# A change to a kernel

A Trainium2 kernel in raw Bass. Each change is traced through the code before it is run; then its result is given, and at the end why.

## The inputs

From the reference program:

~~~python
D_MODEL = 2048
BATCH = 1
SEQ = 256
DEPTH = 1
ATT_HEADS = 16
ATT_KV_HEADS = 2
HEAD_DIM = 64
ATT_WIDTH = ATT_HEADS * HEAD_DIM
KV_WIDTH = ATT_KV_HEADS * HEAD_DIM
GROUP = ATT_HEADS // ATT_KV_HEADS
WINDOW = 128
BLOCK = 128
ROT_DIM = HEAD_DIM // 4
ROPE_THETA = 500000.0
HG_HEADS = 8
HG_EXPAND = 128
HG_HEAD_V = 128
HG_F_WIDTH = HG_HEADS * HG_EXPAND
HG_V_WIDTH = HG_HEADS * HG_HEAD_V
CHUNK = 64
N_LB = DEPTH + 1
FFN_HIDDEN = ((8 * D_MODEL // 3 + 255) // 256) * 256
N_MOD = 6
IN_COLS = ATT_WIDTH + 2 * KV_WIDTH + 2 * HG_F_WIDTH + 2 * HG_V_WIDTH + 2 * D_MODEL
EPS = 1e-6
PLE_DIM = 256
ATT_HEAD_DIM = 64
ATT_WIDTH_2 = D_MODEL // 2
ATT_HEADS_2 = ATT_WIDTH_2 // ATT_HEAD_DIM
BAND_CHUNKS = 9
MAX_REL_DIST = 256
GLA_HEADS = 4
GLA_WIDTH = D_MODEL // 2
GLA_DV = GLA_WIDTH // GLA_HEADS
GLA_KEY_WIDTH = GLA_WIDTH // 2
GLA_DK = GLA_KEY_WIDTH // GLA_HEADS
GLA_GATE_RANK = 16
GLA_GATE_TAU = 16.0
MIX_WIDTH = ATT_WIDTH_2 + GLA_WIDTH
D_FF = 5632
CONV_WIDTH = 3
def setup_inputs(seed=0):
    out = dict(first_inputs(seed))
    for name, value in second_inputs(seed + 1).items():
        if name != "x":
            out[name + "_2"] = value
    return out
def setup_inputs(seed=0):
    import zlib
    import numpy as np
    out = dict(_drawn_inputs(seed))
    spreads = {}
    factors = {'attn_sinks': 2.68,
     'hg_lower_bounds': 3.502,
     'gla_norm_w_2': 3.563,
     'b_ffn_conv_2': 4.668,
     'norm_ple_w_2': 27.221,
     'att_rel_bias_2': 3.854}
    for name, (base, spread) in spreads.items():
        noise = np.random.default_rng([zlib.crc32(name.encode()), seed]).standard_normal(out[name].shape)
        drawn = base * np.exp(spread * noise) if base else spread * noise
        out[name] = __import__('jax').numpy.asarray(drawn.astype(out[name].dtype))
    for name, factor in factors.items():
        out[name] = (out[name] * factor).astype(out[name].dtype)
    return out
~~~

## The kernel

This version passes the check below. Parts that the changes do not touch are left out, as marked.

~~~python
from contextlib import ExitStack, contextmanager
import numpy as np
import concourse.bass as bass
from concourse import mybir
from concourse.alu_op_type import AluOpType as ALU
ACT = mybir.ActivationFunctionType
AX_X = mybir.AxisListType.X
F32 = mybir.dt.float32
F32R = mybir.dt.float32r
I32 = mybir.dt.int32
P = 128
TOK = 256
TT = TOK // P
D = 2048
KD = D // P
COLS = 512
KU = 4
EPS = 1e-6
ATT_H, KV_H, HD = 16, 2, 64
# ... lines 20 to 22 left out
CHUNK = 64
# ... lines 24 to 35 left out
GLA_H, GLA_DV, GLA_DK = 4, 256, 128
GLA_W = GLA_H * GLA_DV
RANK = 16
# ... lines 39 to 49 left out
INV_FREQ = np.float32(ROPE_THETA) ** (-np.arange(0, 2 * ROT_HALF, 2, dtype=np.float32)
# ... lines 51 to 56 left out
    def __init__(self, plan, iters, groups, mod=None, quarters=False, pair0=0, tight=False):
# ... lines 58 to 116 left out
        plan.fill = [a + iters * b for a, b in zip(plan.fill, per)]
        self.q0, self.qper = list(plan.q), [0, 0]
        self.pair, self.use = [], []
# ... lines 120 to 125 left out
        plan.q = [a + iters * b for a, b in zip(plan.q, self.qper)]
# ... lines 127 to 132 left out
        at = self.split_at[j] + h
        after = self.split_turn
# ... lines 135 to 143 left out
        at = next(n for n, x in enumerate(self.items) if x[1:] == ("half", idx))
# ... lines 145 to 159 left out
    def done(self, i, g):
        g_, j, h, _ = self.halves[self.end[g] - 1]
        return 4 + self.split0 + i * self.split_turn + self.split_at[j] + h + 1
# ... lines 163 to 169 left out
        self.n, self.split, self.fill, self.q, self.mod_units = 0, 0, [0] * 4, [0, 0], 0
# ... lines 171 to 181 left out
        self.mix_in2 = Phase(self, 1, [full] * 8 + [None] + [full] * 4
                             + [half] * (D // COLS))
# ... lines 184 to 272 left out
    return {8: [(0, 3), (3, 6), (6, 8)], 4: [(0, 2), (2, 4)], 0: []}[n]
def bank_uses(plan):
    uses = [("c", (1, 0, 0, 0)), ("norm0", (2, 2, 2, 2)), ("cols", (1, 0, 0, 0)), ("bias", (1, 0, 0, 0)),
            ("ada", (4, 0, 0, 0)), ("first_kv", (0, 1, 0, 0)), ("first_qh", (0, 0, 1, 1))]
    for at in sorted(SIDE):
        uses += SIDE[at]
# ... lines 279 to 285 stand in the diff
        ("norm3", (2, 2, 2, 2)), ("up2_0", (FFN_PARTS[0][1],) * 4),
        ("up2_1", (FFN_PARTS[1][1],) * 4),
        ("norm4", (2, 2, 2, 2))]
UNCOUNTED = ("first_kv", "first_qh", "up1_0", "up1_1", "up2_0", "up2_1")
def bank_bases(plan):
    at, full, base, full_base = [0] * 4, [0] * 4, {}, {}
    for name, uses in bank_uses(plan):
        base[name], full_base[name] = tuple(at), tuple(full)
        at = [a + u for a, u in zip(at, uses)]
# ... lines 295 to 304 left out
def build_program(nc, a, out):
    plan = Plan()
    bank0, bank_full0 = bank_bases(plan)
    with ExitStack() as ctx:
        def sb(name, shape, dt=F32):
            return ctx.enter_context(nc.sbuf_tensor(name, shape, dt))
        sems = {}
        def sem(name):
            if name not in sems:
                sems[name] = ctx.enter_context(nc.semaphore(name))
            return sems[name]
        X0 = -(-nc.sbuf_base // 32) * 32
        x = sb("x", [P, TT, D])
        tokbuf = sb("tokbuf", [P, TT, D])
        h_both = sb("h_both", [P, 2, KD, TOK], F32R)
        h_hi, h_lo = h_both[:, 0, :, :], h_both[:, 1, :, :]
        raw = sb("raw", [P, 4, KU, COLS])
        w_hi = sb("w_hi", [P, 4, 2, COLS], F32R)
        w_lo = sb("w_lo", [P, 4, 2, COLS], F32R)
        GATE0 = -(-nc.sbuf_base // 32) * 32
        gate_row = sb("gate_row", [P, D])
        tmp = sb("tmp", [P, 2, 2, TOK])
        ident = sb("ident", [P, P])
        ones = sb("ones", [P, P])
        cols = sb("cols", [P, P])
        mod_cols = sb("mod_cols", [P, 5 * KD])
        a_cols = sb("a_cols", [P, 2, KD])
        conv_cols = sb("conv_cols", [P, 4, 2 * FFN // P])
        band = sb("band", [P, 3 * P])
        level_mask = sb("level_mask", [P, len(LEVELS), P])
        causal = sb("causal", [P, P])
        scan_keep = sb("scan_keep", [P, COLS])
# ... lines 337 to 342 stand in the diff
        gla_gain = sb("gla_gain", [P, GLA_DV])
        lb = sb("lb", [P, 6, HG_H])
        mx = sb("mx", [P, 2, 4, TT, 4])
        nmx = sb("nmx", [P, 2, 4, TT, 4])
        rsum = sb("rsum", [P, 2, 4, TT, 4])
        esink = sb("esink", [P, 4, TT, 4])
        den = sb("den", [P, 2, 4, TT, 4])
        rden = sb("rden", [P, 2, 4, TT, 4])
        hstat = sb("hstat", [P, 2, 2, 16])
        ends = sb("ends", [P, 2, 8, TOK // CHUNK])
# ... lines 353 to 402 left out
        junk = place("junk", 50, [P, D])
# ... lines 404 to 408 left out
        q2_t = place("q2_t", 0, [P, ATT_H // 2, TOK])
        k2_t = place("k2_t", 8, [P, ATT_H // 2, TOK])
        va = place("va", 16, [P, TT, A2])
# ... lines 412 to 414 left out
        qg = place("qg", 52, [P, GLA_H, TOK])
        kg = place("kg", 56, [P, GLA_H, TOK])
        w_up_g = place("w_up_g", 60, [RANK, GLA_H * GLA_DK])
        gate_lr = place("gate_lr", 62, [RANK, TOK])
        vg = place("vg", 24, [P, TT, A2])
# ... lines 420 to 434 left out
        part_sq = place("part_sq", 49, [P, 2, TT, D // COLS])
        part_sq4 = place("part_sq4", 59, [P, TT, D // COLS])
        out_row = place("out_row", 48, [P, D])
        pairs = ctx.enter_context(nc.psum_tensor("psum", [P, 4, COLS], F32))
        psum = [pairs[:, 2 * n:2 * n + 2, :] for n in range(2)]
        bank = ctx.enter_context(nc.psum_tensor("bank", [P, 4, COLS], F32))
# ... lines 441 to 446 left out
        split_hi, split_lo, w_used = sem("split_hi"), sem("split_lo"), sem("w_used")
        psum_free = [sem("psum_free0"), sem("psum_free1")]
        bank_full = [sem(f"bank_full{n}") for n in range(4)]
        bank_free = [sem(f"bank_free{n}") for n in range(4)]
# ... lines 451 to 463 left out
        def fill(name, b, k=0):
            return 1 + bank0[name][b] + k
        def filled(name, b, k=0):
            return bank_full0[name][b] + k + 1
        def emptied(name, b, k=0):
            return fill(name, b, k) + 1
# ... lines 470 to 548 left out
        def mod_pe(pe, ph, i, g, only=None):
# ... lines 550 to 560 left out
        def mod_dve(dve, ph, i, g, only=None):
# ... lines 562 to 586 left out
        def split_w_hi(act, ph, i, first, last):
            for idx in range(first, last):
                m, slot, inc, _, rs, h, full, ncol = ph.half(i, idx)
                act.wait_ge(raw_full[rs], full)
                act.wait_ge(w_used, m + 1)
                nc.scalar.activation(w_hi[:, slot, :, 0:ncol], raw[:, rs, 2 * h:2 * h + 2, 0:ncol],
                                     ACT.Copy).then_inc(split_hi, inc)
        def split_w_lo(dve, ph, i, first, last):
            for idx in range(first, last):
                m, slot, _, _, rs, h, full, ncol = ph.half(i, idx)
                for kind, turn, n, number, inc in ph.vector_items(i, idx):
                    if kind == "mod":
                        add_mod(dve, ph, turn, n, number, inc)
                        continue
                    dve.wait_ge(split_hi, m + 1)
                    nc.vector.tensor_tensor(w_lo[:, slot, :, 0:ncol],
                                            raw[:, rs, 2 * h:2 * h + 2, 0:ncol],
                                            w_hi[:, slot, :, 0:ncol].bitcast(F32),
                                            ALU.subtract).then_inc(split_lo, inc)
        def span(ph, g, final=False, part=None):
# ... lines 607 to 613 left out
        def products(pe, ph, i, g, hi, lo, k_first=0, transposed=False, ready=None,
                     hidden=None, part=None):
            ps = psum[ph.pair[g]]
            start, stop = (ph.end[g - 1] if g else 0), ph.end[g]
            part = part or (0, stop - start)
            if part[0] == 0:
                pe.wait_ge(psum_free[ph.pair[g]], ph.free(i, g))
            for idx in range(start + part[0], start + part[1]):
                _, slot, inc, m, _, _, _, ncol = ph.half(i, idx)
                pe.wait_ge(split_lo, 8 + m + 1)
                if hidden and hidden[2] == 0 and idx % 2 == 0:
                    pe.wait_ge(hidden[0], hidden[1] + ph.halves[idx][3] // 4)
                if ready:
                    tile_ready(pe, ready, (k_first + ph.halves[idx][3]) // 2)
                for kk in range(2):
                    k = k_first + ph.halves[idx][3] + kk
                    first = idx == start and kk == 0
                    last = idx == stop - 1 and kk == 1
                    wh, wl = w_hi[:, slot, kk, :], w_lo[:, slot, kk, :]
                    if not transposed:
                        for t in range(TT):
                            o = ps[:, t, 0:ncol]
                            xh, xl = hi[:, k, t * P:(t + 1) * P], lo[:, k, t * P:(t + 1) * P]
                            pe.matmul(o, xh, wh[:, 0:ncol], start=first, stop=False,
                                      skip_group_check=True)
                            pe.matmul(o, xh, wl[:, 0:ncol], start=False, stop=False,
                                      skip_group_check=True)
                            mm = pe.matmul(o, xl, wh[:, 0:ncol], start=False, stop=last,
                                           skip_group_check=True)
                    else:
                        for f in range(-(-ncol // P)):
                            n = min(P, ncol - f * P)
                            o = ps[0:n, f // 2, (f % 2) * TOK:(f % 2 + 1) * TOK]
                            fh, fl = wh[:, f * P:f * P + n], wl[:, f * P:f * P + n]
                            pe.matmul(o, fh, hi[:, k, :], start=first and f % 2 == 0, stop=False,
                                      skip_group_check=True)
                            pe.matmul(o, fh, lo[:, k, :], start=False, stop=False,
                                      skip_group_check=True)
                            mm = pe.matmul(o, fl, hi[:, k, :], start=False, stop=last,
                                           skip_group_check=True)
                mm.then_inc(w_used, inc)
# ... lines 655 to 770 left out
        def transpose_pair_pe(pe, stage, src, b, r=None, first=0):
            pe.wait_ge(bank_free[b % 4], fill(stage, b % 4, b // 4))
            for k in range(2):
                for t in range(TT):
                    o = bank[:, b % 4, (2 * k + t) * P:(2 * k + t + 1) * P]
                    tile = src[:, t, (first + 2 * b + k) * P:(first + 2 * b + k + 1) * P]
                    if r is None:
                        mm = pe.transpose(o, tile, ident[:])
                    else:
                        mm = pe.matmul(o, tile, diag[:, t, :], start=(k == 0 and t == 0),
                                       stop=(k == 1 and t == 1), skip_group_check=True)
            mm.then_inc(bank_full[b % 4], 1)
        def up_products(pe, ph, i, g, stage, ready=None, part=(0, 8)):
# ... lines 784 to 818 left out
        def normed_products(pe, ph, stage, r, transposed=False, up=None):
            for b in range(4):
                transpose_pair_pe(pe, stage, x, b, r)
            for h in range(KD // 2):
                if up:
                    up_products(pe, ph, 0, 0, up, ready=stage, part=(h, h + 1))
                else:
                    products(pe, ph, 0, 0, h_hi, h_lo, transposed=transposed, ready=stage, part=(h, h + 1))
                if h < 4:
                    transpose_pair_pe(pe, stage, x, 4 + h, r)
        def split_act(act, stage, hi, tiles, gain=None, shift=None, between=None, ahead=4):
            for b in range(tiles // 2):
                if between and b > ahead:
                    split_w_hi(act, between, 0, b - 1, b)
                if shift is not None:
                    act.wait_ge(sem(f"{stage}_scaled"), b + 1)
                    nc.scalar.activation(hi[:, 2 * b:2 * b + 2, :], tmp[:, b % 2, :, :], ACT.Copy
                                         ).then_inc(sem(f"{stage}_hi"), 1)
                    continue
                act.wait_ge(bank_full[b % 4], filled(stage, b % 4, b // 4))
                if gain is None:
                    nc.scalar.activation(hi[:, 2 * b:2 * b + 2, :],
                                         bank[:, b % 4, :].rearrange("p (k t) -> p k t", k=2),
                                         ACT.Copy).then_inc(sem(f"{stage}_hi"), 1)
                    continue
                for k in range(2):
                    f = 2 * b + k
                    nc.scalar.activation(hi[:, f, :], bank[:, b % 4, k * TOK:(k + 1) * TOK],
                                         ACT.Identity, scale=gain[:, f:f + 1]
                                         ).then_inc(sem(f"{stage}_hi"), 1)
            if between:
                split_w_hi(act, between, 0, 7, 8)
        def gained_pair_act(act, stage, b, gain):
            act.wait_ge(bank_full[b % 4], filled(stage, b % 4, b // 4))
            for k in range(2):
                f = 2 * b + k
                nc.scalar.activation(h_hi[:, f, :], bank[:, b % 4, k * TOK:(k + 1) * TOK], ACT.Identity,
                                     scale=gain[:, f:f + 1]).then_inc(sem(f"{stage}_hi"), 1)
        def gained_pair_dve(dve, stage, b, gain):
            dve.wait_ge(sem(f"{stage}_hi"), 2 * b + 2)
            for k in range(2):
                f = 2 * b + k
                ins = nc.vector.scalar_tensor_tensor(
                    h_lo[:, f, :], bank[:, b % 4, k * TOK:(k + 1) * TOK], gain[:, f:f + 1],
                    h_hi[:, f, :].bitcast(F32), ALU.mult, ALU.subtract)
            ins.then_inc(bank_free[b % 4], 1)
        def split_dve(dve, stage, hi, lo, tiles, gain=None, shift=None, between=None, ahead=4):
# ... lines 866 to 870 left out
            if shift is not None:
                for b in range(tiles // 2):
# ... lines 873 to 875 left out
                    for k in range(2):
                        f = 2 * b + k
                        ins = nc.vector.tensor_scalar(
                            tmp[:, b % 2, k, :], bank[:, b % 4, k * TOK:(k + 1) * TOK],
                            gain[:, f:f + 1], shift[:, f:f + 1], ALU.mult, ALU.add)
                    ins.then_inc(sem(f"{stage}_scaled"), 1)
# ... lines 882 to 889 left out
            for b in range(tiles // 2):
# ... lines 891 to 900 left out
                for k in range(2):
                    f = 2 * b + k
                    ins = nc.vector.scalar_tensor_tensor(
                        lo[:, f, :], bank[:, b % 4, k * TOK:(k + 1) * TOK], gain[:, f:f + 1],
                        hi[:, f, :].bitcast(F32), ALU.mult, ALU.subtract)
                ins.then_inc(bank_free[b % 4], 1)
            if between:
                split_w_lo(dve, between, 0, 7, 8)
        def tile_ready(pe, stage, b):
            if isinstance(stage, list):
                stage, b = stage[b]
            pe.wait_ge(bank_free[b % 4], emptied(stage, b % 4, b // 4))
        def squares_act(act, src):
            for t in range(TT):
                if t:
                    act.wait_ge(sem("squares"), t)
                nc.scalar.activation(junk0[:], src[:, t, :], ACT.Square,
                                     accum_out=stats[:, 0, t:t + 1]).then_inc(sem("squares"), 1)
        def rms_pool(pool, chain, r):
            pool.wait_ge(sem("squares"), 2 * (r + 1))
            chain(nc.gpsimd.tensor_scalar(stats[:, r, 2:4], stats[:, r, 0:2], 1.0 / D, EPS,
                                          ALU.mult, ALU.add))
            nc.gpsimd.tensor_tensor(stats[:, r, 2:4], stats[:, r, 2:4], minus_half[:, 0:2],
                                    ALU.pow).then_inc(sem("rms"), 1)
        def normed_dve(dve, r):
            dve.wait_ge(sem("rms"), r + 1)
            for t in range(TT):
                nc.vector.tensor_scalar(diag[:, t, :], ident[:], stats[:, r, 2 + t:3 + t], None,
                                        ALU.mult).then_inc(sem("normed"), 1)
        def part_squares_act(act, r, src, sums, c, second=None):
            for t in range(TT):
                if second and t:
                    act.wait_ge(second, 1)
                nc.scalar.activation(junk[:, t * COLS:(t + 1) * COLS], src(t), ACT.Square,
                                     accum_out=sums[:, t, c]).then_inc(sem(f"part_squares{r}"), 1)
                act.wait_ge(sem(f"part_squares{r}"), TT * PART[r] + t + 1)
            PART[r] += 1
        PART = [0] * 8
# ... lines 939 to 944 stand in the diff
                for t in range(TT):
                    part = slice(c * COLS, (c + 1) * COLS)
                    nc.vector.scalar_tensor_tensor(x[:, t, part], tokbuf[:, t, part], stats[:, r, 2 + t:3 + t],
                                                   x[:, t, part], ALU.mult, ALU.add
                                                   ).then_inc(sem("x_ready"), 1)
            part_sums_dve(dve, r + 1, part_sq[:, 1])
        def residual_squares_act(act, r):
            for c in range(D // COLS):
                for t in range(TT):
                    act.wait_ge(sem("x_ready"), 8 * (r // 2) + 2 * c + t + 1)
                    part = slice(c * COLS, (c + 1) * COLS)
                    nc.scalar.activation(junk[:, t * COLS:(t + 1) * COLS], x[:, t, part], ACT.Square,
                                         accum_out=part_sq[:, 1, t, c:c + 1]
                                         ).then_inc(sem(f"part_squares{r + 1}"), 1)
                    act.wait_ge(sem(f"part_squares{r + 1}"), TT * c + t + 1)
        def scores_pe(pe, r, b, q, k, k_tile):
            for hh in range(4):
# ... lines 962 to 965 left out
                pe.wait_ge(bank_free[hh], fill(f"attn{r}_s{b}", hh))
                pe.matmul(o[:, 0:P], q[rows_, h // 2, 0:P], kk[:, 0:P], start=True, stop=False,
                          skip_group_check=True)
                mm = pe.matmul(o[:, P:3 * P], q[rows_, h // 2, P:2 * P], kk, start=False, stop=True,
                               skip_group_check=True)
                mm.then_inc(bank_full[hh], 1)
# ... lines 972 to 974 left out
        def softmax_dve(dve, chain, r, b, s, mask):
            if r == 1:
                dve.wait_ge(sem("toep_masked"), 1)
            for hh in range(4):
                h = 4 * b + hh
                dve.wait_ge(bank_full[hh], filled(f"attn{r}_s{b}", hh))
                start = sinks[:, h:h + 1] if r == 0 else LOWEST
                for t, part in ((0, slice(0, P)), (1, slice(P, 3 * P))):
                    added = mask[:, part] if r == 0 else toep_back(h, (t + 1) * P)
                    ins = nc.vector.tensor_tensor_reduce(s[:, hh, part], bank[:, hh, part],
                                                         added, 1.0, start, ALU.add, ALU.max,
                                                         mx[:, r, b, t, hh:hh + 1])
                ins.then_inc(bank_free[hh], 1)
            dve.wait_ge(bank_free[3], emptied(f"attn{r}_s{b}", 3))
# ... lines 989 to 994 left out
        def softmax_act(act, r, b, s):
            act.wait_ge(sem(f"attn{r}_max"), b + 1)
            for hh in range(4):
                for t, part in ((0, slice(0, P)), (1, slice(P, 3 * P))):
                    nc.scalar.activation(s[:, hh, part], s[:, hh, part], ACT.Exp,
                                         bias=nmx[:, r, b, t, hh:hh + 1],
                                         accum_out=rsum[:, r, b, t, hh:hh + 1]
# ... lines 1002 to 1005 left out
        def turn_pe(pe, r, b, s):
            pe.wait_ge(sem(f"attn{r}_exp"), EXPS[r] * (b + 1))
            for hh in range(4):
                pe.wait_ge(bank_free[hh], fill(f"attn{r}_t{b}", hh))
                for n in range(3):
                    mm = pe.transpose(bank[:, hh, n * P:(n + 1) * P], s[:, hh, n * P:(n + 1) * P],
# ... lines 1012 to 1020 left out
        def values_pe(pe, r, b, p_, v):
# ... lines 1022 to 1024 left out
            for hh in range(4):
# ... lines 1026 to 1031 left out
                mm = pe.matmul(bank[:, 0, hi_:hi_ + HD], p_[:, hh, 2 * P:3 * P], v[:, 1, c:c + HD],
# ... lines 1033 to 1181 left out
        at = 0
# ... lines 1183 to 1189 left out
        def gain_of(name):
            return cols[:, ROW[name]:ROW[name] + KD]
# ... lines 1192 to 1245 left out
                    sp.wait_ge(sem("x_ready"), 8)
# ... lines 1247 to 1285 left out
        def _(act):
# ... lines 1287 to 1336 left out
            for g in range(4, len(ph.groups)):
                for s, part in enumerate(parts(ph, g)):
# ... lines 1339 to 1355 left out
                    if part[1] == ph.end[g] - (ph.end[g - 1] if g else 0):
                        act.wait_ge(w_used, ph.done(0, g))
                        ps, free = psum[ph.pair[g]], psum_free[ph.pair[g]]
# ... lines 1359 to 1385 left out
                    if at == (5, 0):
                        for b in range(4):
                            act.wait_ge(bank_full[b], filled("rope", b))
                            nc.scalar.activation(q_t[:, 2 * b:2 * b + 2, :],
                                                 bank[:, b, :].rearrange("p (k t) -> p k t", k=2),
                                                 ACT.Copy).then_inc(bank_free[b], 1)
                    if at == (5, 1):
                        act.wait_ge(bank_full[0], filled("rope4", 0))
                        nc.scalar.activation(k_t[:], bank[:, 0, :].rearrange("p (k t) -> p k t", k=2),
                                             ACT.Copy).then_inc(bank_free[0], 1)
# ... lines 1396 to 1407 left out
                    if at == (19, 0):
                        act.wait_ge(w_used, ph.done(0, 18))
# ... lines 1410 to 1424 left out
            for part, (g0, n) in enumerate(FFN_PARTS):
                ph = plan.up1[part]
                def up1_act(i, begun=0):
                    split_w_hi(act, ph, i, *span(ph, 0, part=(begun, 8)))
                    act.wait_ge(w_used, ph.done(i, 0))
                    act.wait_ge(sem("hid_product"), g0 + i + 1)
                    nc.scalar.activation(act_g[:], pairs[:, :, TOK:], ACT.Copy).then_inc(sem("gate_low"), 1)
                    act.wait_ge(sem("gate_sum"), g0 + i + 1)
                    nc.scalar.activation(act_g[:], act_g[:], ACT.Silu).then_inc(sem("silu"), 1)
                    split_w_hi(act, ph, i, *span(ph, 1))
                    act.wait_ge(w_used, ph.done(i, 1))
                    nc.scalar.activation(act_u[:], bank[:, :, TOK:], ACT.Copy).then_inc(sem("up_low"), 1)
# ... lines 1437 to 1441 left out
                with turns(act, ph.iters) as i:
                    for g in range(2):
                        split_w_hi(act, ph, i, *span(ph, g))
                        if part == 0:
                            act.wait_ge(w_used, ph.done(i, g))
                            nc.scalar.activation(tokbuf[:, :, bass.ds(i * 2 * COLS + g * COLS, COLS)],
                                                 psum[g][:], ACT.Copy).then_inc(psum_free[g], 1)
                        else:
                            act.wait_ge(psum_free[g], ph.freed(i, g))
                            for t in range(TT):
# ... lines 1452 to 1458 stand in the diff
            act.dma_start(raw_lr[:], cut(W_in2, 0, KD, LR0, RANK)).then_inc(sem("lr_full"), 16)
# ... lines 1460 to 1473 stand in the diff
                                             ).then_inc(sem("gate_exp"), 1)
                        act.wait_ge(sem("gate_exp"), 1)
                        nc.scalar.activation(ebuf[0][:], ebuf[0][:], ACT.Ln, bias=1.0
                                             ).then_inc(sem("gate_ln"), 1)
                    if at == (11, 0):
                        act.wait_ge(sem("gla_sum"), 2)
                        nc.scalar.activation(ebuf[0][:], lg[:], ACT.Exp).then_inc(sem("gla_exp"), 1)
                        nc.scalar.activation(ebuf[1][:], lg[:], ACT.Exp, scale=-1.0
                                             ).then_inc(sem("gla_exp"), 1)
                        act.wait_ge(sem("gla_diff"), 1)
                        nc.scalar.activation(k_end[:], k_end[:], ACT.Exp).then_inc(sem("gla_exp"), 1)
# ... lines 1485 to 1518 stand in the diff
                                      ).then_inc(sem("p_full"), 16)
                    if at == (12, 1):
                        split_act(act, "ple", p_hi, 2)
                    if at in TURN_2:
                        turn_act(act, 1, TURN_2[at], pt2)
                    if at in SCORES_2:
                        softmax_act(act, 1, SCORES_2[at], sm2)
                    if at == (10, 1):
                        split_act(act, "att1", att1_hi, A2 // P)
# ... lines 1528 to 1531 left out
                    if at == (15, 1):
                        split_act(act, "heads1", h_hi[:, A2 // P:, :], GLA_W // P)
            def proj_act(n, j):
                ph = plan.proj[n]
                act.wait_ge(w_used, ph.done(0, j))
# ... lines 1537 to 1553 left out
            for part, (g0, n) in enumerate(FFN_PARTS):
                ph = plan.up2[part]
                def up2_act(i, begun=0):
                    for g in range(2):
                        split_w_hi(act, ph, i, *span(ph, g, part=(2 if g else begun, 8)))
                        act.wait_ge(w_used, ph.done(i, g))
# ... lines 1560 to 1565 left out
                        dst = (act_g, act_u)[g]
# ... lines 1567 to 1609 left out
            act.wait_ge(sem("rms"), 7)
# ... lines 1611 to 1647 left out
            act.wait_ge(sem("rms"), 9)
# ... lines 1649 to 1652 left out
        def _(dve):
# ... lines 1654 to 1848 left out
            for part, (g0, n) in enumerate(FFN_PARTS):
# ... lines 1850 to 1877 left out
                def down1_dve(i):
                    for g in range(2):
# ... lines 1880 to 1887 left out
                        if part == 1:
                            dve.wait_ge(w_used, ph.done(i, g))
                            y = tokbuf[:, :, bass.ds(i * 2 * COLS + g * COLS, COLS)]
                            if i or g:
                                dve.wait_ge(sem("part_squares3"), 4 * i + 2 * g)
                            if g == 1:
                                dve.wait_ge(bank_free[3], emptied("mod_down1", 3, i))
                            nc.vector.tensor_tensor(whole[:], y, psum[g][:], ALU.add).then_inc(psum_free[g], 1)
                            dve.wait_ge(psum_free[g], ph.freed(i, g))
                            nc.vector.tensor_tensor(
                                y, whole[:], gate_row[:, bass.ds(i * 2 * COLS + g * COLS, COLS)].unsqueeze(1)
                                .to_broadcast([P, TT, COLS]), ALU.mult).then_inc(sem("y_gated"), 1)
                            if i + g < 2:
                                split_w_lo(dve, ph, i, *span(ph, g, part=(last - 1, last)))
                if part == 0:
                    with turns(dve, ph.iters) as i:
                        down1_dve(i)
                else:
# ... lines 1906 to 1921 stand in the diff
                        nc.vector.tensor_tensor(xs, xs, psum[ph.pair[g]][:], ALU.add
                                                ).then_inc(psum_free[ph.pair[g]], 1)
                    if at in VALUES_2:
                        values_dve(dve, chain, 1, VALUES_2[at])
                    if at in SCORES_2:
                        softmax_dve(dve, chain, 1, SCORES_2[at], sm2, None)
                    if at == (9, 2):
                        for f in range(GLA_H):
                            if f % 2 == 0:
                                dve.wait_ge(bank_full[f // 2], filled("gate", f // 2))
                            bias = cols[:, ROW["b_gla_gate_2"] + f:ROW["b_gla_gate_2"] + f + 1]
                            ins = nc.vector.tensor_scalar(k_end[:, f, :],
                                                          bank[:, f // 2, (f % 2) * TOK:(f % 2 + 1) * TOK],
                                                          bias, None, ALU.add)
                            if f % 2:
                                ins.then_inc(bank_free[f // 2], 1)
                        for b in range(2):
                            dve.wait_ge(bank_free[b], emptied("gate", b))
# ... lines 1940 to 1942 left out
                    if at == (10, 1):
# ... lines 1944 to 1947 left out
                        flat = lg[:].rearrange("p h t -> p (h t)")
# ... lines 1949 to 1958 left out
                    if at == (2, 2):
                        for b in range(4):
                            dve.wait_ge(bank_full[b], filled("conv", b))
# ... lines 1962 to 1968 left out
                    if at == (11, 1):
# ... lines 1970 to 1975 left out
                        nc.vector.tensor_tensor(ebuf[1][:], ebuf[1][:], kg[:], ALU.mult).then_inc(sem("gla_fac"), 1)
                        dve.wait_ge(sem("gla_exp"), 3)
                        nc.vector.tensor_tensor(k_end[:], k_end[:], kg[:], ALU.mult).then_inc(sem("rec1_k_ready"), 1)
# ... lines 1979 to 2090 left out
                dve.wait_ge(sem("rms"), 8 + t)
# ... lines 2092 to 2232 left out
                nc.gpsimd.tensor_tensor(one, one, minus_half[:, 0:1], ALU.pow).then_inc(sem("rms"), 1)
        @block.tensor
        def _(pe):
# ... lines 2236 to 2272 left out
            for g in range(4, len(ph.groups)):
                for s, part in enumerate(parts(ph, g)):
# ... lines 2275 to 2283 left out
                    if at in ((5, 0), (5, 1)):
                        pe.wait_ge(sem("roped"), 4)
                        for b in (range(4) if s == 0 else (4,)):
                            name = "rope" if b < 4 else "rope4"
                            pe.wait_ge(bank_free[b % 4], fill(name, b % 4))
                            for n in range(2):
                                for t in range(TT):
                                    pair = 2 * b + n
                                    mm = pe.transpose(
# ... lines 2293 to 2295 left out
                            mm.then_inc(bank_full[b % 4], 1)
# ... lines 2297 to 2302 left out
                    if at == (5, 2):
                        pe.wait_ge(bank_free[0], emptied("rope4", 0))
                        for b in range(1, 4):
                            pe.wait_ge(bank_free[b], emptied("rope", b))
# ... lines 2307 to 2309 left out
                    if at == (10, 1):
                        pe.wait_ge(bank_free[0], emptied("attn0_v3", 0))
# ... lines 2312 to 2336 left out
                    if at == (27, 0):
                        pe.wait_ge(sem("merged_sum"), 4)
                        transpose_pe(pe, "merged_c", tokbuf, 4, first=12)
            pe.wait_ge(sem("normed"), 4)
            normed_products(pe, plan.up1[0], "norm1", 2, up="up1_0")
            for part, (g0, n) in enumerate(FFN_PARTS):
# ... lines 2343 to 2349 left out
                with turns(pe, ph.iters) as i:
                    for g in range(2):
                        last = ph.end[g] - (ph.end[g - 1] if g else 0)
                        products(pe, ph, i, g, hid_hi, hid_lo, hidden=(sem("hid_lo"), g0 + 2, g),
                                 part=(0, last - 2))
# ... lines 2355 to 2363 stand in the diff
                    if g < 13:
                        products(pe, ph, 0, g, h_hi, h_lo, transposed=g < 4 or g in (6, 7, 8), part=part)
                    else:
                        products(pe, ph, 0, g, att1_hi, att1_lo, ready="att1" if g == 13 else None, part=part)
                    if at == (6, 0):
                        for n in (4, 5):
                            pe.wait_ge(psum_free[ph.pair[n]], ph.freed(0, n))
                    if at in VALUES_2:
                        values_pe(pe, 1, VALUES_2[at], pt2, va)
# ... lines 2373 to 2377 left out
                    if at in SCORES_2:
                        scores_pe(pe, 1, SCORES_2[at], q2_t, k2_t, lambda h: h // 2)
                    if at == (9, 2):
                        pe.wait_ge(bank_free[1], emptied("low_rank", 1))
                        pe.wait_ge(sem("w_up_g_full"), 16)
                        for f in range(GLA_H):
                            if f % 2 == 0:
                                pe.wait_ge(bank_free[f // 2], fill("gate", f // 2))
                            mm = pe.matmul(bank[:, f // 2, (f % 2) * TOK:(f % 2 + 1) * TOK],
                                           w_up_g[:, f * P:(f + 1) * P], gate_lr[:], start=(f % 2 == 0),
                                           stop=(f % 2 == 1), skip_group_check=True)
                            if f % 2:
                                mm.then_inc(bank_full[f // 2], 1)
                    if at == (10, 1):
                        pe.wait_ge(bank_free[0], emptied("attn1_v3", 0))
# ... lines 2393 to 2397 left out
                    if at == (2, 1):
                        pe.wait_ge(sem("conv_full"), 32)
                        for b in range(4):
                            pe.wait_ge(bank_free[b], fill("conv", b))
                            pe.transpose(bank[:, b, 0:nconv], conv_rows[:, b, :], ident[0:nconv, 0:nconv]
                                         ).then_inc(bank_full[b], 1)
                    if at == (4, 0):
                        pe.wait_ge(sem("lr_lo"), 1)
                        pe.wait_ge(bank_free[1], fill("low_rank", 1))
                        o = bank[0:RANK, 1, 0:TOK]
                        for k in range(KD):
                            pe.matmul(o, lr_hi[:, k, :], h_hi[:, k, :], start=k == 0, stop=False,
                                      skip_group_check=True)
                            pe.matmul(o, lr_hi[:, k, :], h_lo[:, k, :], start=False, stop=False,
                                      skip_group_check=True)
                            mm = pe.matmul(o, lr_lo[:, k, :], h_hi[:, k, :], start=False, stop=k == KD - 1,
                                           skip_group_check=True)
                        mm.then_inc(bank_full[1], 1)
# ... lines 2416 to 2430 left out
            with turns(pe, ph.iters) as i:
                for g in range(2):
                    products(pe, ph, i, g, h_hi[:, A2 // P:, :], h_lo[:, A2 // P:, :],
                             ready="heads1" if g == 0 else None)
# ... lines 2435 to 2509 left out
~~~

## The check

Each version is built for the chip and then run in the instruction-level simulator with its race detector on. The run must end, and the outputs must be finite and agree with the reference within bounds. A version can fail by a data race, a semaphore race, a deadlock, NaN or inf, wrong values, a read of memory that it has not written, or a refusal by the build. The simulator fills memory that was never written with NaN and refuses most reads of bytes that still belong to an earlier tile. The race detector takes semaphore waits and drains, with what follows from them, as order. Queue order serves between TensorE's matmuls and transposes, except in the row-tile case below; on another engine it does not order a compute instruction's write after an earlier compute instruction's read, whatever the distance. It also counts as data races, when nothing orders them, two engines on one PSUM bank and 32-partition quadrant, reads included; two matmuls from different row tiles of one tiling mode into one bank and quadrant; and two Pool instructions in which different Q7 cores both read or both write the same 16 partitions, the cores being counted from each operand's start partition. A wait on an engine's compute instruction covers its earlier compute instructions. Most reads of SBUF or PSUM bytes last written under another tensor's name are refused, padding included.

## Change 1, to the kernel above

~~~diff
--- before.py
+++ after.py
@@ -279,7 +279,7 @@
     uses += [
         ("norm1", (2, 2, 2, 2)), ("up1_0", (FFN_PARTS[0][1],) * 4), ("mod_down0", (0, 0, 0, 2)),
         ("up1_1", (FFN_PARTS[1][1],) * 4), ("mod_down1", (0, 0, 0, 2)),
-        ("norm2", (2, 2, 2, 2))]
+        ("norm2", (2, 2, 2, 2)), ("r_row", (1, 0, 0, 0))]
     for at in sorted(SIDE_2):
         uses += SIDE_2[at]
     return uses + [
@@ -337,6 +337,7 @@
         stats = sb("stats", [P, 8, 4])
         minus_half = sb("minus_half", [P, 16])
         diag = sb("diag", [P, TT, P])
+        r_row = sb("r_row", [P, TOK])
         trig = sb("trig", [P, 2, TT, ROT_HALF])
         sinks = sb("sinks", [P, ATT_H])
         hg_gain = sb("hg_gain", [P, HG_D])
@@ -939,6 +940,17 @@
         def part_sums_dve(dve, r, sums):
             dve.wait_ge(sem(f"part_squares{r}"), TT * D // COLS)
             nc.vector.tensor_reduce(stats[:, r, 0:2], sums, AX_X, ALU.add).then_inc(sem("squares"), 2)
+        def residual_columns_dve(dve, r, c):
+            for t in range(TT):
+                part = slice(c * COLS, (c + 1) * COLS)
+                nc.vector.scalar_tensor_tensor(x[:, t, part], tokbuf[:, t, part], stats[:, r, 2 + t:3 + t],
+                                               x[:, t, part], ALU.mult, ALU.add
+                                               ).then_inc(sem("x_ready"), 1)
+        def residual_square_act(act, r, c, t):
+            act.wait_ge(sem("x_ready"), 8 * (r // 2) + 2 * c + t + 1)
+            nc.scalar.activation(junk[:, t * COLS:(t + 1) * COLS], x[:, t, c * COLS:(c + 1) * COLS], ACT.Square,
+                                 accum_out=part_sq[:, 1, t, c:c + 1]).then_inc(sem(f"part_squares{r + 1}"), 1)
+            act.wait_ge(sem(f"part_squares{r + 1}"), TT * c + t + 1)
         def residual_dve(dve, chain, r):
             dve.wait_ge(sem("rms"), r + 1)
             for c in range(D // COLS):
@@ -1452,7 +1464,14 @@
                                 nc.scalar.activation(junk[:, t * COLS:(t + 1) * COLS], whole[:, t, :], ACT.Square, accum_out=part_sq[:, 0, t, bass.ds(i * 2 + g, 1)]
                                                      ).then_inc(sem("part_squares3"), 1)
                             act.wait_ge(sem("part_squares3"), 2 * (2 * i + g + 1))
-            residual_squares_act(act, 3)
+            for c in range(D // COLS):
+                residual_square_act(act, 3, c, 0)
+                for b in (2 * c, 2 * c + 1):
+                    if b > 4:
+                        split_w_hi(act, plan.mix_in2, 0, b - 1, b)
+                    gained_pair_act(act, "norm2", b, gain_of("norm_mix_w_2"))
+                residual_square_act(act, 3, c, 1)
+            split_w_hi(act, plan.mix_in2, 0, 7, 8)
             act.dma_start(conv_rows[:, 0:3, :], a["w_ffn_conv_2"].rearrange("l t (j p) -> j (l t) p", p=P)
                           ).then_inc(sem("conv_full"), 16)
             act.dma_start(conv_rows[:, 3, :], tiles_of(a["b_ffn_conv_2"])).then_inc(sem("conv_full"), 16)
@@ -1460,14 +1479,14 @@
             act.dma_start(toep[:], bass.AP(tensor=bias_tab.tensor, offset=DIST - (P - 1),
                                            ap=[[1, P], [2 * DIST + 1, ATT_H], [1, TOK]])
                           ).then_inc(sem("toep_full"), 16)
-            split_act(act, "norm2", h_hi, KD, gain_of("norm_mix_w_2"), between=plan.mix_in2)
-            act.wait_ge(sem("rms"), 5)
-            act.dma_start(w_up_g[:], a["w_gla_gate_up_2"][0]).then_inc(sem("w_up_g_full"), 16)
             ph = plan.mix_in2
             for g in range(len(ph.groups)):
                 for s, part in enumerate(parts(ph, g)):
                     at = g, s
                     split_w_hi(act, ph, 0, *span(ph, g, part=part if g else ((4, 8), (8, 8), (8, 8))[s]))
+                    if at == (1, 0):
+                        act.wait_ge(sem("rms"), 5)
+                        act.dma_start(w_up_g[:], a["w_gla_gate_up_2"][0]).then_inc(sem("w_up_g_full"), 16)
                     if at == (10, 0):
                         act.wait_ge(sem("gate_abs"), 1)
                         nc.scalar.activation(ebuf[0][:], ebuf[0][:], ACT.Exp, scale=-1.0
@@ -1485,34 +1504,21 @@
                     if at == (3, 0):
                         act.wait_ge(sem("lr_full"), 16)
                         nc.scalar.activation(lr_hi[:], raw_lr[:], ACT.Copy).then_inc(sem("lr_hi"), 1)
-                    if at == (4, 1):
-                        act.wait_ge(bank_full[1], filled("low_rank", 1))
-                        nc.scalar.activation(gate_lr[:], bank[0:RANK, 1, 0:TOK], ACT.Copy).then_inc(bank_free[1], 1)
-                    if g <= 12 and s == 2:
+                    if g in (4, 5, 9, 10, 11, 12) and s == 2:
                         act.wait_ge(w_used, ph.done(0, g))
                         ps, free = psum[ph.pair[g]], psum_free[ph.pair[g]]
-                        flat = ps[:].rearrange("p b (f t) -> p (b f) t", t=TOK)
-                        if g < 2:
-                            nc.scalar.activation(q2_t[:, 4 * g:4 * g + 4, :], flat, ACT.Copy,
-                                                 scale=HD ** -0.5).then_inc(free, 1)
-                        elif g < 4:
-                            nc.scalar.activation(k2_t[:, 4 * (g - 2):4 * (g - 1), :], flat, ACT.Copy
-                                                 ).then_inc(free, 1)
-                        elif g < 6:
-                            nc.scalar.activation(va[:, :, (g - 4) * COLS:(g - 3) * COLS], ps[:], ACT.Copy
-                                                 ).then_inc(free, 1)
-                        elif g == 6:
-                            nc.scalar.activation(qg[:], flat, ACT.Copy).then_inc(free, 1)
-                        elif g == 7:
-                            nc.scalar.activation(kg[:], flat, ACT.Copy).then_inc(free, 1)
+                        if g < 6:
+                            dst, kind = va[:, :, (g - 4) * COLS:(g - 3) * COLS], ACT.Copy
                         elif g < 11:
-                            nc.scalar.activation(
-                                tokbuf[:, :, D // 2 + (g - 9) * COLS:D // 2 + (g - 8) * COLS],
-                                ps[:], ACT.Silu).then_inc(free, 1)
+                            dst = tokbuf[:, :, D // 2 + (g - 9) * COLS:D // 2 + (g - 8) * COLS]
+                            kind = ACT.Silu
                         else:
                             act.wait_ge(bank_full[3], filled("attn1_s3", 3))
-                            nc.scalar.activation(vg[:, :, (g - 11) * COLS:(g - 10) * COLS], ps[:], ACT.Copy
-                                                 ).then_inc(free, 1)
+                            dst, kind = vg[:, :, (g - 11) * COLS:(g - 10) * COLS], ACT.Copy
+                        for t in range(TT):
+                            ins = nc.scalar.activation(dst[:, t, :], ps[:, t, :], kind,
+                                                       scale=stats[:, 4, 2 + t:3 + t])
+                        ins.then_inc(free, 1)
                     if at == (12, 0):
                         act.wait_ge(bank_full[1], filled("gate", 1))
                         act.dma_start(p_tok[:], a["p_2"].rearrange("l b (t p) c -> p (l b t) c", p=P)
@@ -1906,16 +1912,44 @@
                     for i in range(ph.iters):
                         down1_dve(i)
             part_sums_dve(dve, 3, part_sq[:, 0])
-            split_w_lo(dve, plan.mix_in2, 0, 3, 4)
             dve.wait_ge(sem("y_gated"), 4)
-            residual_dve(dve, chain, 3)
-            normed_dve(dve, 4)
-            split_dve(dve, "norm2", h_hi, h_lo, KD, gain_of("norm_mix_w_2"), between=plan.mix_in2)
+            dve.wait_ge(sem("rms"), 4)
+            residual_columns_dve(dve, 3, 0)
+            residual_columns_dve(dve, 3, 1)
+            for b in range(KD // 2):
+                if b >= 4:
+                    split_w_lo(dve, plan.mix_in2, 0, b - 1, b)
+                gained_pair_dve(dve, "norm2", b, gain_of("norm_mix_w_2"))
+                if b < 2:
+                    residual_columns_dve(dve, 3, 2 + b)
+            split_w_lo(dve, plan.mix_in2, 0, 7, 8)
+            part_sums_dve(dve, 4, part_sq[:, 1])
             ph = plan.mix_in2
             for g in range(len(ph.groups)):
                 for s, part in enumerate(parts(ph, g)):
                     at = g, s
                     split_w_lo(dve, ph, 0, *span(ph, g, part=part if g else ((4, 8), (8, 8), (8, 8))[s]))
+                    if at == (0, 1):
+                        normed_dve(dve, 4)
+                    if at == (0, 2):
+                        dve.wait_ge(bank_full[0], filled("r_row", 0))
+                        nc.vector.tensor_copy(r_row[:], bank[:, 0, 0:TOK]).then_inc(bank_free[0], 1)
+                        dve.wait_ge(bank_free[0], emptied("r_row", 0))
+                    if at == (4, 1):
+                        dve.wait_ge(bank_full[1], filled("low_rank", 1))
+                        nc.vector.tensor_tensor(gate_lr[:], bank[0:RANK, 1, 0:TOK], r_row[0:RANK, :], ALU.mult
+                                                ).then_inc(bank_free[1], 1)
+                    if g in (0, 1, 2, 3, 6, 7) and s == 2:
+                        dve.wait_ge(w_used, ph.done(0, g))
+                        flat = psum[ph.pair[g]][:].rearrange("p b (f t) -> p (b f) t", t=TOK)
+                        per_token = r_row[:].unsqueeze(1).to_broadcast([P, 4, TOK])
+                        if g < 2:
+                            ins = nc.vector.scalar_tensor_tensor(q2_t[:, 4 * g:4 * g + 4, :], flat, HD ** -0.5,
+                                                                 per_token, ALU.mult, ALU.mult)
+                        else:
+                            dst = k2_t[:, 4 * (g - 2):4 * (g - 1), :] if g < 4 else (qg if g == 6 else kg)[:]
+                            ins = nc.vector.tensor_tensor(dst, flat, per_token, ALU.mult)
+                        ins.then_inc(psum_free[ph.pair[g]], 1)
                     if g > 12 and s == 1:
                         dve.wait_ge(w_used, ph.done(0, g))
                         xs = x[:, :, (g - 13) * COLS:(g - 12) * COLS]
@@ -2355,9 +2389,21 @@
                         mod_pe(pe, ph, i, g)
                         products(pe, ph, i, g, hid_hi, hid_lo, hidden=(sem("hid_lo"), g0 + 2, g),
                                  part=(last - 2, last))
+            ph = plan.mix_in2
+            for b in range(4):
+                pe.wait_ge(sem("x_ready"), 8 + 2 * (b // 2 + 1))
+                transpose_pair_pe(pe, "norm2", x, b)
+            for h in range(KD // 2):
+                products(pe, ph, 0, 0, h_hi, h_lo, transposed=True, ready="norm2", part=(h, h + 1))
+                if h < 4:
+                    pe.wait_ge(sem("x_ready"), 8 + 2 * (h // 2 + 3))
+                    transpose_pair_pe(pe, "norm2", x, 4 + h)
             pe.wait_ge(sem("normed"), 6)
-            ph = plan.mix_in2
-            normed_products(pe, ph, "norm2", 4, transposed=True)
+            pe.wait_ge(bank_free[0], fill("r_row", 0))
+            for t in range(TT):
+                mm = pe.matmul(bank[:, 0, t * P:(t + 1) * P], ones[:], diag[:, t, :], start=t == 0,
+                               stop=t == TT - 1, skip_group_check=True)
+            mm.then_inc(bank_full[0], 1)
             for g in range(1, len(ph.groups)):
                 for s, part in enumerate(parts(ph, g)):
                     at = g, s
~~~

### Trace

1. Hunks in order.
- `bank_uses`: adds `("r_row", (1, 0, 0, 0))` after `norm2`, one more use of bank 0.
- New `r_row` [128, 256] fp32, 1 KiB per partition.
- New helpers `residual_columns_dve`, `residual_square_act`: x, tokbuf, stats, junk, part_sq, `x_ready`, `part_squares4`.
- Scalar: squares interleaved with `gained_pair_act` and weight splits; the `w_up_g` DMA moves to (1,0).
- Scalar: `gate_lr`, q2_t, k2_t, qg, kg copies removed; va, tokbuf and vg copies take `scale=stats[:, 4, 2+t]`.
- Vector: residual per column, `gained_pair_dve`, splits 3..7, `part_sums_dve(4)`; then diag, r_row, gate_lr, q2_t, k2_t, qg, kg in the group loop.
- Tensor: plain transposes of x behind `x_ready`, g=0 products, then an r_row matmul from `ones` and `diag`.

2. Algebra. h becomes gain·x without r. Does every reader restore r? Groups g<13 read h: 0 to 3, 6 and 7 multiply by `per_token` on Vector; 4, 5, 9 to 12 use the per-partition scale on Scalar, tokens being partitions there. Group 8 is `None`; the length table gives `0: []`, so it should have no parts. The old branch `elif g < 11` would have formed index g-9 = -1 for it, which agrees. The low-rank product is multiplied by `r_row[0:RANK, :]` before the gate bias. Silu receives scale inside the function, as func(scale·in). Groups 13 up read att1, not h. Nothing misses r.

3. r_row values. `ones.T @ diag[:, t, :]` puts r of token n in column n on all 128 partitions. The t=0 matmul has `start`, clearing the bank's bits; t=1 writes columns 128 to 255 with clear bits and overwrites. The Trainium skill's PSUM page states that disjoint columns after one clearing matmul behave so. The fill of `ones` is not printed; its name is the only evidence of its value.

4. Bank counts. norm2 uses each bank twice; r_row is the next use of bank 0. PE waits `fill("r_row", 0)`, which needs the second norm2 release by `gained_pair_dve` at b=4. Vector waits `filled("r_row", 0)`, copies, increments `bank_free[0]` and waits `emptied`. Later stages derive their counts by name and shift together. r_row is absent from `UNCOUNTED`, and it does increment `bank_full[0]`, so the count agrees.

5. x_ready. Starting at 8 (`sp.wait_ge(sem("x_ready"), 8)`), each column block adds 2. Transposes b=0,1 read columns 0..511 and wait 10; b=2,3 wait 12; h=0,1 transpose b=4,5 (columns 1024..1535) and wait 14; h=2,3 wait 16. Scalar squares wait 9, 10, up to 16. All match the written columns. Vector later blocks write other columns of x than those being transposed.

6. Does the interleaving deadlock? First trips: Vector residual blocks 0, 1; PE transposes 0..3; Scalar square(0,0), gained 0, 1; Vector gained 0, block 2, gained 1, block 3. Product 0 needs tile 0 and split 0; transpose 4 follows with x_ready 14. Middle: Scalar at c=2 does square (13), gained 4, split hi 4 after product 0, gained 5 after transpose 5, which follows product 1. Vector b=4 does split lo 3 then gained 4; split hi 3 was already available, since the old code split lo 3 before norm2. b=5 does lo 4 after hi 4.

7. Last trips: c=3 has hi 5 after product 1, gained 6 after product 2, hi 6, gained 7 after product 3, which needs lo 3 and tile 3. Both precede on Vector. Then square(3,1), hi 7 after product 3. Vector does lo 7, then `part_sums_dve` waits for 8 squares, already issued before hi 7. No cycle. Indices split are 3..7 on Vector and 4..7 on Scalar, the same sets as before on Scalar; `span` then resumes as before.

8. rms and diag. part_sums gives `squares` its increment of 2, Pool raises rms to 5, Vector `normed_dve` at (0,1) waits it. PE waits normed 6 only after product 7, whose splits precede (0,1). Vector (0,0) splits need slots freed by the g=0 products, which are done before that PE wait. (0,2) then waits for the matmul. Scalar at (1,0) waits rms 5, produced without Scalar beyond its own completed squares. That wait also covers stats for the scaled copies. Closed.

9. Same-engine hazards. Junk half t is rewritten one block later, after `act.wait_ge(sem(f"part_squares{r + 1}"), TT * c + t + 1)`. r_row is read after Vector's own `emptied` wait. tokbuf is read after `y_gated` 4.

10. q2_t and k2_t change writer. Does PE still see them? At (6,0) PE waits only groups 4 and 5. If pairs alternate, products of 4 and 5 begin with `pe.wait_ge(psum_free[ph.pair[g]], ph.free(i, g))`, covering Vector's releases of groups 2 and 3, hence 0 and 1. The counters are shared by Scalar and Vector, but each increment follows a PE group that waited for the previous release, so one order exists.

11. qg and kg. Vector reads kg at (11,1), having written it at (7,2). Vector's later splits wait on `split_hi`, Scalar's splits wait on w_used, and the PE groups behind those waited on the psum release of groups 6 and 7. Ordered. The junk bytes that the squares write under qg were last written by Scalar; Vector's wait for 8 squares covers them. Left-out qg readers cannot be checked directly.

12. gate_lr. PE at (9,2) waits `emptied("low_rank", 1)`, now signalled by the Vector multiply. The write is [16, 256] from partition 0, matching both inputs. w_up_g still lands behind rms 5 and PE still waits `w_up_g_full`.

13. Legality. Each Vector product has one PSUM input and one SBUF input, fp32, starting at partition 0. The broadcast form already occurs with gate_row. Scalar `Copy` with a [P,1] scale is a new pairing: the earlier pointer scales in the printed lines use `Identity`. The ScalarE page of the Trainium skill gives scale as an immediate or pointer for every ACTIVATE, and the bias stays at its default. No rule refuses it.

14. h reuse. Scalar writes h_hi only after a norm2 transpose, behind all up and down products in PE order; h_lo follows `norm2_hi`. The conv, raw_lr and toep DMAs now follow more work than before, so earlier readers remain covered. SBUF grows by 1 KiB; the total cannot be formed from the printed lines.

15. Weighing: no fault was found. The riskiest access is PE reading q2_t and k2_t now written by Vector; it is closed by the `psum_free` wait at the head of groups 4 and 5. Remaining doubt lies in Copy's pointer scale, the space and unseen qg readers. The forecast is a pass.

Verdict before the run: it passes the check (chance of passing: 77 in 100).

### Result

The version passed the check. It also gave the right result on a Trainium2 chip.

## Why change 1 passed

A near version deadlocked:

~~~text
DeadlockException: Deadlock detected!
simulate(): machine quiescent with 13 timeline(s) still parked — deadlock:
  Core 0: DVE waits for ACT, ACT waits for PL, PL waits for DVE.
  The program has branches, so an instruction said to be still to come may never run.
  Core 0: DVE is stuck at I-7634 (TensorTensor, kernel.py:603): split_hi (Sem104) is 488 and must be >= 489. ACT I-3723 (Activation, kernel.py:593) would add 1, but comes 2 instructions after I-3720, where ACT is stuck; 263 more instructions would add to it.
[cut]
~~~

From that version to this one:

~~~diff
--- before.py
+++ after.py
@@ -1480,6 +1480,4 @@
                                            ap=[[1, P], [2 * DIST + 1, ATT_H], [1, TOK]])
                           ).then_inc(sem("toep_full"), 16)
-            act.wait_ge(sem("rms"), 5)
-            act.dma_start(w_up_g[:], a["w_gla_gate_up_2"][0]).then_inc(sem("w_up_g_full"), 16)
             ph = plan.mix_in2
             for g in range(len(ph.groups)):
@@ -1487,4 +1485,7 @@
                     at = g, s
                     split_w_hi(act, ph, 0, *span(ph, g, part=part if g else ((4, 8), (8, 8), (8, 8))[s]))
+                    if at == (1, 0):
+                        act.wait_ge(sem("rms"), 5)
+                        act.dma_start(w_up_g[:], a["w_gla_gate_up_2"][0]).then_inc(sem("w_up_g_full"), 16)
                     if at == (10, 0):
                         act.wait_ge(sem("gate_abs"), 1)
@@ -1923,4 +1924,5 @@
                     residual_columns_dve(dve, 3, 2 + b)
             split_w_lo(dve, plan.mix_in2, 0, 7, 8)
+            part_sums_dve(dve, 4, part_sq[:, 1])
             ph = plan.mix_in2
             for g in range(len(ph.groups)):
@@ -1928,6 +1930,4 @@
                     at = g, s
                     split_w_lo(dve, ph, 0, *span(ph, g, part=part if g else ((4, 8), (8, 8), (8, 8))[s]))
-                    if at == (0, 0):
-                        part_sums_dve(dve, 4, part_sq[:, 1])
                     if at == (0, 1):
                         normed_dve(dve, 4)
~~~

The easiest place to break was the ring Scalar, Pool, Vector around `rms` 5. The order rule comes from the code, and the message shows the ring. Pool makes `rms` 5 only after `squares`, which Vector's `part_sums_dve(dve, 4, part_sq[:, 1])` increments.

In the near version Scalar met `act.wait_ge(sem("rms"), 5)` before the group loop, ahead of the first high splits of (0, 0). Vector had `part_sums_dve` behind its (0, 0) `split_w_lo`, which waits for those same splits. The message fits: Vector is stuck at a TensorTensor with `split_hi` at 488 and 489 needed, Scalar's Activation that would add 1 comes 2 instructions after its stuck point, and "ACT waits for PL, PL waits for DVE". The part of the message shown does not print the line of I-3720, but the `rms` wait is the only wait on Pool in the printed Scalar code just ahead of those splits.

Here `part_sums_dve` stands before Vector's loop, after `split_w_lo(dve, plan.mix_in2, 0, 7, 8)`. Its eight squares, and the high split of piece 7, all come earlier on Scalar. Scalar's wait now stands under `if at == (1, 0):`, behind the (0, 0) splits. By the code either move alone opens the ring; neither was run alone.

The trace in hindsight. Step 8 decided it, with steps 6 and 7 ordering the pieces before it. One part of step 8 is false: "produced without Scalar beyond its own completed squares". `part_sums_dve` also stands behind Vector's `gained_pair_dve` for b 0 to 7 and its splits up to piece 7, which need Scalar's `norm2_hi` and `split_hi`. Those are earlier on Scalar too, so the conclusion holds. The closing choice of q2_t as riskiest missed this ring, which the near version shows.

Step 2 rested on the unseen `parts` for group 8, step 3 on the unseen fill of `ones`, step 10 on alternating pairs, step 11 on unseen qg readers. The pass settles these for the simulator, with the pointer scale on `ACT.Copy` and the space; the chip run also gave the right result.

To carry over. When a reduction is moved behind other work in an engine's group loop, trace what each engine must issue before the wait that depends on it; the producing step must not sit behind a split that the waiting engine issues only after that wait.
